# Encoder with Fourier mixing, grouped-query attention, a gated layer and MLPs

A Trainium2 kernel in raw Bass, and a series of changes to it. Each change is traced through the code, then its result is given.

The sync queue loads weight units into two slots of `raw`, the gpsimd queue splits each into a high and a low part in `wsp`, and the tensor queue multiplies them with high and low parts of the activations into `ps`. Attention runs six heads as two groups of three loop trips, each trip walking nine row tiles. For every tile the tensor queue writes scores to `ps` banks 0 to 3, the vector queue takes the row maximum, the scalar queue applies Exp, the vector queue scales `prob`, and the tensor queue transposes it; once for every three tiles it multiplies by the values. Order between queues comes from counting semaphores such as `a_s`, `a_nb`, `a_exp`, `a_p` and `a_t`. Waits inside loops use counts built from the trip, in attention through `n0` for tiles and `m0` for output pieces.

## The inputs

The reference program's inputs, by name, type and shape:

~~~text
x: float32 [1, 1024, 1024]
meta_tokens: float32 [16, 1024]
mix_norm_gain: float32 [2, 1024]
ab_w_in: float32 [1, 1024, 1536]
ab_q_gain: float32 [1, 128]
ab_k_gain: float32 [1, 128]
ab_w_out: float32 [1, 1024, 1024]
c_w_in: float32 [1, 1024, 5120]
c_lb_logits: float32 [2, 2, 1024]
c_o_gain: float32 [1, 1024]
c_w_out: float32 [1, 1024, 1024]
mlp_norm_gain: float32 [2, 1024]
mlp_w1: float32 [2, 1024, 4096]
mlp_w2: float32 [2, 4096, 1024]
final_norm_gain: float32 [1024]
~~~

## The kernel

This version passes the check below. Parts that the changes do not touch are left out, as marked.

~~~python
from contextlib import ExitStack
import numpy as np
import concourse.bass as bass
from concourse import mybir
F32 = mybir.dt.float32
F32R = mybir.dt.float32r
U8 = mybir.dt.uint8
ALU = mybir.AluOpType
ACT = mybir.ActivationFunctionType
AX = mybir.AxisListType
P = 128
D_MODEL = 1024
KT = D_MODEL // P
N_META = 16
SEQ = 1024
TOK = N_META + SEQ
CB = 348
T = 3 * CB
TT = T // 9
EPS = 1e-6
GRID_W = 64
NQ, NKV, HD = 6, 2, 128
GRP = NQ // NKV
D_FOURIER = 256
FG = 64
D_IN_AB = D_FOURIER + (NQ + 2 * NKV) * HD
HALF = TOK // 2
DN = 105
DM = 261
NH = 8
D_IN_C = 5 * D_MODEL
FF = 4 * D_MODEL
CH = 4
NCH = FF // (CH * P)
SROWS = 82
SB = 260
SLOTS = (6, 7, 0, 1, 2, 3, 4, 5)
def in_block(chunk):
    return (0, N_META) if chunk == 0 else (N_META + (chunk - 1) * P, P)
def level_span(lv):
    m = LEVELS[lv - 1]
    return (0, TOK, m) if m < N_META else (N_META, SEQ, m)
ROUNDS = ((1, 2, 3, 4), (5, 6, 7, 8), (0,))
LEVELS = (1, 2, 4, 8, 16, 32, 64)
def encoder(nc, x, meta, mix_gain, ab_w_in, q_gain, k_gain, ab_w_out, c_w_in, lb_logits, o_gain,
# ... lines 46 to 48 left out
    with ctx:
        base = 16512
        row = T * 4
        def at(name, shape, dt, offset):
            return nc.alloc_sbuf_tensor_at(name, shape, dt, offset=base + offset, align_bytes=4)
# ... lines 54 to 125 left out
        ps = ctx.enter_context(nc.psum_tensor("ps", [P, 8, 512], F32))
        def sem(name):
            return ctx.enter_context(nc.semaphore(name))
# ... lines 129 to 134 left out
        h_mk = sem("masks_converted")
        c_sp, c_dve = sem("carrier_sp"), sem("carrier_dve")
        w_land = [sem("unit_landed0"), sem("unit_landed1")]
        w_high = sem("unit_high")
        w_split = sem("unit_split")
        w_used = sem("unit_used")
        z_ready = sem("out_ready")
# ... lines 142 to 148 left out
        g_lba = sem("lower_bound_exp")
        v_init = sem("dve_init")
        n_hi = sem("x_high")
        n_lo = sem("x_low")
# ... lines 153 to 181 left out
        a_ql = sem("q_low")
        a_s = sem("scores_ready")
        a_nb = sem("exp_bias_ready")
        a_exp = sem("exp_done")
        a_p = sem("probs_ready")
        a_t = sem("probs_transposed")
        a_ph = sem("probs_high")
        a_pl = sem("probs_low")
        a_pv = sem("attn_ready")
        a_ev = sem("attn_copied")
        m_h = sem("mix_high")
        m_l = sem("mix_low")
# ... lines 194 to 233 left out
        U_HG, E_HG = 84, 116
        U_MLP1, E_MLP1 = 132, 228
        HG_LAST = E_HG + 104
        AB_COLS = (0, 1, 10, 11, 8, 9, 2, 3, 4, 5, 6, 7)
        NORM_COL = (0, 16, 8, 24, 32)
        OG, QG, KG, LB = 40, 48, 49, 50
        def pieces(a):
            return a.rearrange("p (a b) -> p a b", b=CB)
        def outp(s):
            return ps[:, 3 * s:3 * s + 3, 0:CB]
        def hg_unit(hd, j):
            return U_HG + 9 + (hd - 1) * 6 + j
        def hg_out(hd, j):
            return E_HG + 10 + (hd - 1) * 14 + j
        def paired(t, t0, n, m):
            return bass.AP(tensor=t[:].tensor, offset=t0, ap=[[2 * T, P], [2 * m, n // (2 * m)], [T + m, 2], [1, m]])
        @block.sync
        def _(sp):
            x_rows = x[0]
            nc.sync.dma_start(ident[:], identity).then_inc(s_const, 16)
            small_rows = ((mix_gain, 0, 16), (mlp_gain, 16, 16), (final_gain, 32, 8), (o_gain, 40, 8),
                          (q_gain, 48, 1), (k_gain, 49, 1), (lb_logits, 50, 32))
            for src, r0, n in small_rows:
                nc.sync.dma_start(srow[r0:r0 + n, :], src).then_inc(s_rows, 16)
            nc.sync.dma_start(xst[0:N_META, 0, :], meta).then_inc(s_x[0], 16)
            for i in range(1, 9):
                nc.sync.dma_start(xst[:, i, :], x_rows[(i - 1) * P:i * P, :]).then_inc(s_x[i], 16)
            def load(unit, slot, dst, src, first=False):
                if not first:
                    sp.wait_ge(w_split, unit - 1)
                    nc.sync.sem_inc(c_sp, 1)
                nc.sync.dma_start(dst(raw[:, slot, :]), src).then_inc(w_land[slot], 16)
            def k8(a):
                return a.rearrange("p (k n) -> p k n", k=KT)
            def k4(a):
                return a.rearrange("p (k n) -> p k n", k=CH)
            def flat(a):
                return a
            v_in = ab_w_in.rearrange("(k p) n -> p k n", p=P)
            for j, col in enumerate(AB_COLS):
                load(U_MIX0 + j, j % 2, k8, v_in[:, :, col * P:(col + 1) * P], first=j < 2)
                if j == 1:
                    nc.sync.dma_start(dftf[:], dft_feat).then_inc(s_tab, 16)
                    nc.sync.dma_start(sint[:], sin_tab).then_inc(s_tab, 16)
                    for c in range(2):
                        nc.sync.dma_start(tabs[0:DN, c, 0:4, :], dft_tok[c, 0:4 * DN].rearrange("(j p) m -> p j m", p=DN)).then_inc(s_tab, 16)
                        nc.sync.dma_start(tabs[0:HALF + 1 - 4 * DN, c, 4, :], dft_tok[c, 4 * DN:HALF + 1]).then_inc(s_tab, 16)
            v_out = ab_w_out.rearrange("(k p) n -> p k n", p=P)
            for j in range(8):
                load(U_OUT0 + j, j % 2, k8, v_out[:, :, j * P:(j + 1) * P])
            def mlp(layer, u0):
                v1 = w1[layer].rearrange("(k p) n -> p k n", p=P)
                v2 = w2[layer].rearrange("(c k p) n -> p c k n", p=P, k=CH)
                def up(c, u):
                    for j in range(CH):
                        load(u + j, j % 2, k8, v1[:, :, bass.ds(c * (CH * P) + j * P, P)])
                def down(c, u):
                    for j in range(CH):
                        load(u + j, j % 2, k4, v2[:, c, :, j * 2 * P:(j + 1) * 2 * P] if isinstance(c, int)
                             else v2[:, bass.ds(c, 1), :, j * 2 * P:(j + 1) * 2 * P].rearrange("p o k n -> p (o k) n"))
                up(0, u0)
                with sp.Fori(0, 3) as i:
                    up(i * 2 + 1, i * 16 + (u0 + 4))
                    down(i * 2, i * 16 + (u0 + 8))
# ... lines 298 to 304 left out
            def head_in(unit, slot, section, hd):
                load(unit, slot, k8, v_c[:, :, section, bass.ds(hd * P, P)])
            def head_out(unit, slot, hd):
                load(unit, slot, flat, c_w_out[bass.ds(hd * P, P), :])
            for j, section in enumerate((1, 2, 0, 3)):
                head_in(U_HG + j, j % 2, section, 0)
            sp.wait_ge(z_ready, E_HG)
            nc.sync.dma_start(mskf[:], masks).then_inc(s_msk, 16)
            for j, section in enumerate((1, 2, 0, 3)):
                head_in(U_HG + 4 + j, j % 2, section, 1)
            head_in(U_HG + 8, 0, 4, 0)
            def head_loads(hd):
                u = hg_unit(hd, 0)
                for j, (section, of) in enumerate(((1, 1), (2, 1), (0, 1), (None, -1), (3, 1), (4, 0))):
                    if section is None:
                        head_out(u + j, (j + 1) % 2, hd - 1)
                    else:
                        head_in(u + j, (j + 1) % 2, section, hd + of)
            with sp.Fori(1, 7) as hd:
                head_loads(hd)
            head_out(U_HG + 45, 1, 6)
# ... lines 326 to 328 left out
            for i in range(8):
                for half in range(2):
                    sp.wait_ge(e_d if half == 0 else e_a, i + 1)
                    nc.sync.dma_start(out[0, i * P:(i + 1) * P, half * 512:(half + 1) * 512],
                                      ost[:, i, half * 512:(half + 1) * 512]).then_inc(s_out, 16)
            sp.wait_ge(s_out, 16 * 16)
        @block.gpsimd
        def _(pool):
            one = ones[:, 0:1].to_broadcast([P, 1024])
            def split(unit, slot, n_slot, first=False):
                pool.wait_ge(w_land[slot], n_slot)
                if not first:
                    pool.wait_ge(w_used, unit - 1)
                nc.gpsimd.tensor_tensor(wsp[:, slot, 0, :], raw[:, slot, :], one, ALU.mult).then_inc(w_high, 1)
                pool.wait_ge(w_high, unit + 1)
                nc.gpsimd.tensor_tensor(wsp[:, slot, 1, :], raw[:, slot, :], wsp[:, slot, 0, :], ALU.subtract).then_inc(w_split, 1)
            pool.wait_ge(v_init, 1)
            for u in range(2):
                split(u, u % 2, 16, first=True)
# ... lines 348 to 351 left out
        def _(act):
            A = nc.scalar.activation
# ... lines 354 to 357 left out
            def finish(n, k, split=True):
                if n:
                    act.wait_ge(z_free, (E_OUT0, E_MLP0 + 88, HG_LAST, E_MLP1 + 88)[n - 1] + k + 1)
                else:
                    act.wait_ge(t_dve, 9)
                if split:
                    A(xh[:, k, :], h[:, k, :], ACT.Copy, scale=small[:, NORM_COL[n] + k:NORM_COL[n] + k + 1]).then_inc(n_hi, 1)
                if k >= 3:
                    act.wait_ge(n_ssq, 7 * n + k - 2)
                A(ssq[:] if k == 0 else tmp[:, k % 2, :], h[:, k, :], ACT.Square).then_inc(n_sq, 1)
            def norm(n):
                act.wait_ge(n_sum, n + 1)
                A(stat[0:TT, 0, :], ps[0:TT, 6, 0:9], ACT.Sqrt, bias=eps[0:TT, :], scale=1.0 / D_MODEL).then_inc(n_sd, 1)
                for c in range(3):
                    act.wait_ge(n_bc, 3 * n + c + 1)
                    A(rms[:, c * CB:(c + 1) * CB], ps[:, (7, 6, 7)[c], 0:CB], ACT.Copy).then_inc(n_rc, 1)
# ... lines 374 to 391 left out
                    act.wait_ge(r_kp, 3 * jj)
                elif jj > 2:
                    act.wait_ge(r_ss, jj - 2)
                A(y[:, 5, :], tmp[:, jj % 2, :], ACT.Square).then_inc(r_sq, 1)
                if jj < 2:
                    if jj == 1:
                        act.wait_ge(r_k, 1)
                    for c in range(3):
                        act.wait_ge(r_kp, 3 * jj + c + 1)
                        A(y[:, 4, c * CB:(c + 1) * CB], ps[:, (6, 7, 6)[c], 0:CB], ACT.Sqrt, bias=eps[:, :], scale=1.0 / HD).then_inc(r_kq, 1)
                    act.wait_ge(r_k, jj + 1)
                    A(kh[:, jj, :], tmp[:, jj % 2, :], ACT.Copy).then_inc(r_kh, 1)
            act.wait_ge(r_ss, 6)
            A(qsc[0:TT, :, :], ps[0:TT, 7, 0:96].rearrange("p (h c) -> p h c", c=16)[:, :, 0:9], ACT.Sqrt,
              bias=eps[0:TT, :], scale=1.0 / HD).then_inc(r_qr, 1)
            for g in range(5):
                n = min(4, 18 - 4 * g)
                act.wait_ge(av_t, g + 1)
                A(vth[0:TT, 4 * g:4 * g + n, :], ps[0:TT, g, 0:n * P].rearrange("p (a b) -> p a b", b=P), ACT.Copy).then_inc(av_h, 1)
            def attend(hd, hh, kv):
                n0 = hh * 9 + kv * 27
                if not (kv == 0 and isinstance(hh, int)):
                    act.wait_ge(a_s, n0)
                A(qh[:], y[:, bass.ds(hd, 1), :].rearrange("p o t -> p (o t)"), ACT.Copy).then_inc(a_qh, 1)
                for i in range(9):
                    act.wait_ge(a_nb, n0 + (i + 1))
                    if i == 0:
                        act.wait_ge(a_t, n0)
                    else:
                        act.wait_ge(a_t, n0 + (i - 1))
                    A(prob[0:TT, i % 2, 0:TOK].rearrange("p (a b) -> p a b", b=SB), ps[0:TT, 0:4, 0:SB], ACT.Exp,
                      bias=amax[0:TT, 2 * (i % 2) + 1:2 * (i % 2) + 2], scale=qsc[0:TT, bass.ds(hd, 1), i:i + 1].rearrange("p a b -> p (a b)"),
                      accum_out=amax[0:TT, 4:5]).then_inc(a_exp, 1)
                    if i:
                        high(n0, i - 1)
                high(n0, 8)
            def high(n0, i):
                act.wait_ge(a_t, n0 + (i + 1))
                for b in range(3):
                    ins = A(pth[0:TT, 3 * b:3 * b + 3, (i % 3) * TT:(i % 3 + 1) * TT], ps[0:TT, 4 + b, 0:3 * TT].rearrange("p (a b) -> p a b", b=TT), ACT.Copy)
                ins.then_inc(a_ph, 1)
            act.wait_ge(r_qs, 1)
            for kv in range(2):
                with act.Fori(0, 3) as hh:
                    attend(hh + 3 * kv, hh, kv)
            for k in range(8):
                if k == 0:
                    act.wait_ge(a_ev, 18)
                A(mh[:, SLOTS[k], :], y[:, SLOTS[k], :], ACT.Copy).then_inc(m_h, 1)
            for k in range(KT):
                finish(1, k)
            norm(1)
            def hidden(e, l, c0, j):
                act.wait_ge(z_free, e + (j + 1))
                A(tmp[:, j % 2, :], tmp[:, j % 2, :], ACT.Square).then_inc(l_s, 1)
                act.wait_ge(l_s, l + (j + 1))
                A(ah[:, c0, j, :], tmp[:, j % 2, :], ACT.Copy).then_inc(l_h, 1)
            def mlp(layer, e0, n_next, split):
                l0 = 32 * layer
                for j in range(CH):
                    hidden(e0, l0, 0, j)
                with act.Fori(0, 3) as i:
                    for b in range(2):
                        for j in range(CH):
                            hidden(i * 24 + (e0 + 4 + 12 * b), i * 8 + (l0 + 4 + 4 * b), (b + 1) % 2, j)
                for j in range(CH):
                    hidden(e0 + 76, l0 + 28, 1, j)
                for k in range(KT):
# ... lines 460 to 462 left out
            def gates(hd):
                for d in range(2):
                    A(zf[:, d, 0:TOK], zf[:, d, 0:TOK], ACT.Sigmoid).then_inc(h_sg, 1)
                A(zq[:, 0:TOK], zq[:, 0:TOK], ACT.Silu).then_inc(h_sg, 1)
            def o_copy(hd):
                for r, group in enumerate(ROUNDS):
                    t0, n = in_block(group[0])
                    n *= len(group)
                    act.wait_ge(h_o, 3 * hd + (r + 1))
                    A(tmp[:, 0, t0:t0 + n], ps[:, 6 + r % 2, 0:n], ACT.Copy).then_inc(h_oe, 1)
                act.wait_ge(h_oe, 3 * hd + 3)
                A(sqo[:], tmp[:, 0, :], ACT.Square).then_inc(h_osq, 1)
            def o_norm(hd):
                act.wait_ge(h_os, hd + 1)
                A(stat[0:TT, 0, :], ps[0:TT, 7, 0:9], ACT.Sqrt, bias=eps[0:TT, :], scale=1.0 / P).then_inc(h_sd, 1)
                A(tmp[:, 1, :], tmp[:, 1, :], ACT.Silu).then_inc(h_gt, 1)
                act.wait_ge(h_og, hd + 1)
                A(oh[:], tmp[:, 0, :], ACT.Copy).then_inc(h_oh, 1)
            def v_copy(hd):
                for r, group in enumerate(ROUNDS):
                    c0, n, rows = group[0], len(group), in_block(group[0])[1]
                    act.wait_ge(h_vt, 3 * hd + (r + 1))
                    A(vt[0:rows, c0:c0 + n, :], ps[0:rows, 6 + r % 2, 0:n * P].rearrange("p (a b) -> p a b", b=P), ACT.Copy).then_inc(h_ve, 1)
            def pair_keys(hd, lv):
                if lv == 1:
                    act.wait_ge(h_tr, hd + 1)
                else:
                    act.wait_ge(h_uk, 7 * hd + (lv - 1))
                t0, n, m = level_span(lv)
                for s in range(2):
                    src, dst = (a.rearrange("p (b s j) -> p b s j", s=2, j=m)[:, :, s, :] for a in (kk[:, s, t0:t0 + n], kp[:, t0:t0 + n]))
                    ins = A(dst, src, ACT.Copy)
                ins.then_inc(h_kh, 1)
# ... lines 496 to 510 left out
            def iteration(hd, prev):
                act.wait_ge(z_free, hg_out(hd, 0) if prev else E_HG + 4)
                gates(hd)
                if prev:
                    o_copy(hd - 1)
                    o_norm(hd - 1)
                v_copy(hd)
                for lv in range(1, 8):
                    pair_keys(hd, lv)
                state_parts(hd)
# ... lines 521 to 530 left out
            for i in range(8):
                act.wait_ge(e_t, 8 + i + 1)
                A(ost[:, i, 512:1024], ps[:, (8 + i) % 8, :], ACT.Copy).then_inc(e_a, 1)
        @block.vector
        def _(dve):
            V = nc.vector
            steps = [0]
            def done(ins, loop=None):
                steps[0] += 1
                ins.then_inc(chain, 1)
                dve.wait_ge(chain, steps[0] if loop is None else loop + steps[0])
            V.memset(ones[:], 1.0).then_inc(v_init, 1)
            V.memset(eps[:], EPS)
            V.memset(h[:, :, TOK:T], 0.0)
# ... lines 545 to 563 left out
            def finish(n, k, split=True):
                if split:
                    dve.wait_ge(n_hi, 8 * n + k + 1)
                    V.scalar_tensor_tensor(xl[:, k, :], h[:, k, :], small[:, NORM_COL[n] + k:NORM_COL[n] + k + 1], xh[:, k, :],
                                           ALU.mult, ALU.subtract).then_inc(n_lo, 1)
                if k:
                    dve.wait_ge(n_sq, 8 * n + k + 1)
                    if k > 1:
                        dve.wait_ge(n_ssq, 7 * n + k - 1)
                    V.tensor_tensor(ssq[:], ssq[:], tmp[:, k % 2, :], ALU.add).then_inc(n_ssq, 1)
            def norm(n):
                dve.wait_ge(n_sd, n + 1)
                V.reciprocal(stat[0:TT, 1, :], stat[0:TT, 0, :]).then_inc(n_rs, 1)
                dve.wait_ge(n_rs, n + 1)
                for i in range(9):
                    ins = V.tensor_scalar(tmp[0:TT, 0, i * TT:(i + 1) * TT], ident[0:TT, 0:TT], stat[0:TT, 1, i:i + 1], None, ALU.mult)
                ins.then_inc(n_dg, 1)
                dve.wait_ge(n_rc, 3 * n + 3)
# ... lines 582 to 601 left out
            for ft in range(2):
                dve.wait_ge(f_b, 2 * ft + 2)
                for hm in range(2):
                    c = ps[:, ((5, 6), (1, 2))[ft][hm], :]
                    s = bsin[:, ft, hm, :]
                    m0, n = hm * DM, DM - hm
                    V.tensor_tensor(y[:, 6 + ft, m0:m0 + n], c[:, 0:n], s[:, 0:n], ALU.subtract)
                    lo = 1 - hm
                    hi = n - hm
                    first = TOK - m0 - lo
                    ins = V.tensor_tensor(y[:, 6 + ft, first:first - (hi - lo):-1], c[:, lo:hi], s[:, lo:hi], ALU.add)
                V.memset(y[:, 6 + ft, TOK:T], 0.0).then_inc(f_y, 1)
# ... lines 614 to 642 left out
            V.tensor_scalar(qsc[0:TT, :, :], qsc[0:TT, :, :], float(HD) ** -0.5, None, ALU.mult).then_inc(r_qs, 1)
            dve.wait_ge(r_qs, 1)
            V.memset(prob[:, :, TOK:T], 0.0)
            for g in range(5):
                n = min(4, 18 - 4 * g)
                dve.wait_ge(av_h, g + 1)
                V.tensor_tensor(vtl[0:TT, 4 * g:4 * g + n, :], ps[0:TT, g, 0:n * P].rearrange("p (a b) -> p a b", b=P),
                                vth[0:TT, 4 * g:4 * g + n, :], ALU.subtract).then_inc(av_l, 1)
            def low(n0, i):
                dve.wait_ge(a_ph, n0 + (i + 1))
                for b in range(3):
                    dst = ptl[0:TT, 3 * b:3 * b + 3, (i % 3) * TT:(i % 3 + 1) * TT]
                    src = pth[0:TT, 3 * b:3 * b + 3, (i % 3) * TT:(i % 3 + 1) * TT]
                    ins = V.tensor_tensor(dst, ps[0:TT, 4 + b, 0:3 * TT].rearrange("p (a b) -> p a b", b=TT), src, ALU.subtract)
                ins.then_inc(a_pl, 1)
            def out_copy(hd, m0, j):
                dve.wait_ge(a_pv, m0 + (j + 1))
                nc.vector.sem_inc(c_dve, 1)
                V.tensor_copy(y[:, bass.ds(hd, 1), j * CB:(j + 1) * CB].rearrange("p o t -> p (o t)"), ps[:, 7, 0:CB]).then_inc(a_ev, 1)
            def attend(hd, hh, kv, loop):
                n0 = hh * 9 + kv * 27
                m0 = hh * 3 + kv * 9
                dve.wait_ge(a_qh, hh + (3 * kv + 1))
                dve.wait_ge(a_s, n0)
                V.tensor_tensor(ql[:], y[:, bass.ds(hd, 1), :].rearrange("p o t -> p (o t)"), qh[:], ALU.subtract).then_inc(a_ql, 1)
                dve.wait_ge(a_ql, hh + (3 * kv + 1))
                for i in range(9):
                    mx, nb = amax[0:TT, 2 * (i % 2):2 * (i % 2) + 1], amax[0:TT, 2 * (i % 2) + 1:2 * (i % 2) + 2]
                    dve.wait_ge(a_s, n0 + (i + 1))
                    done(V.tensor_reduce(mx, ps[0:TT, 0:4, 0:SB], AX.XY, ALU.max), loop)
                    V.tensor_scalar(nb, mx, qsc[0:TT, bass.ds(hd, 1), i:i + 1].rearrange("p a b -> p (a b)"), -1.0, ALU.mult, ALU.mult).then_inc(a_nb, 1)
                    dve.wait_ge(a_exp, n0 + (i + 1))
                    done(V.reciprocal(amax[0:TT, 5:6], amax[0:TT, 4:5]), loop)
                    V.tensor_scalar(prob[0:TT, i % 2, 0:TOK], prob[0:TT, i % 2, 0:TOK], amax[0:TT, 5:6], None, ALU.mult).then_inc(a_p, 1)
                    if i:
                        low(n0, i - 1)
                    if i in (4, 7):
                        out_copy(hd, m0, i // 3 - 1)
                low(n0, 8)
                out_copy(hd, m0, 2)
            for kv in range(2):
                first = steps[0]
                with dve.Fori(0, 3) as hh:
                    steps[0] = first
                    attend(hh + 3 * kv, hh, kv, hh * 18)
                steps[0] = first + 3 * 18
            for k in range(8):
                dve.wait_ge(m_h, k + 1)
                if k == 0:
                    dve.wait_ge(a_ev, 18)
                V.tensor_tensor(ml[:, SLOTS[k], :], y[:, SLOTS[k], :], mh[:, SLOTS[k], :], ALU.subtract).then_inc(m_l, 1)
            def add(e, s, k):
                dve.wait_ge(z_ready, e + 1)
                return V.tensor_tensor(pieces(h[:, k, :]), pieces(h[:, k, :]), outp(s), ALU.add).then_inc(z_free, 1)
            for k in range(KT):
                add(E_OUT0 + k, k % 2, k)
                finish(1, k)
            norm(1)
            def relu(e, s, l, j):
                dve.wait_ge(z_ready, e + 1)
                if not isinstance(l, int) or l + j >= 2:
                    dve.wait_ge(l_l, l + (j - 1))
                V.scalar_tensor_tensor(pieces(tmp[:, j % 2, :]), outp(s), 0.0, pieces(rms[:]), ALU.max, ALU.mult).then_inc(z_free, 1)
            def hid_low(l, c0, j):
                dve.wait_ge(l_h, l + (j + 1))
                V.tensor_tensor(al[:, c0, j, :], tmp[:, j % 2, :], ah[:, c0, j, :], ALU.subtract).then_inc(l_l, 1)
            def up(e, l, c0):
                for j in range(CH):
                    relu(e + j, j % 2, l, j)
                    if j:
                        hid_low(l, c0, j - 1)
                hid_low(l, c0, CH - 1)
            def down(e):
                for k in range(KT):
                    add(e + k, k % 2, k)
# ... lines 718 to 730 left out
            mlp(0, E_MLP0, 2, True)
            def store(dst, e, s, count=1):
                dve.wait_ge(z_ready, e + 1)
                V.tensor_tensor(pieces(dst), outp(s), pieces(rms[:]), ALU.mult).then_inc(z_free, count)
            for j, dst in enumerate((zf[:, 0, :], zf[:, 1, :], zq[:], zi[:])):
                store(dst, E_HG + j, j % 2)
# ... lines 737 to 749 left out
            def transform(hd, prev, loop):
                dve.wait_ge(h_sg, 3 * hd + 3)
                if prev:
                    dve.wait_ge(h_ch, hd)
                for d in range(2):
                    ins = V.tensor_scalar(fd[:, d, 0:TOK], zf[:, d, 0:TOK], lbt[:, 1, bass.ds(hd + 8 * d, 1)], lbt[:, 0, bass.ds(hd + 8 * d, 1)],
                                          ALU.mult, ALU.add)
                done(ins, loop)
                if prev:
                    dve.wait_ge(h_o, 3 * hd)
                done(V.tensor_scalar(kk[:, 0, 0:TOK], fd[:, 0, 0:TOK], -1.0, 1.0, ALU.mult, ALU.add), loop)
                done(V.tensor_scalar(kk[:, 1, 0:TOK], fd[:, 1, 0:TOK], -1.0, 1.0, ALU.mult, ALU.add), loop)
                V.tensor_tensor(zf[:, 1, 0:TOK], kk[:, 0, 0:TOK], kk[:, 1, 0:TOK], ALU.add)
                V.tensor_tensor(qq[:, 0, 0:TOK], zq[:, 0:TOK], fd[:, 1, 0:TOK], ALU.mult)
                V.tensor_tensor(qq[:, 1, 0:TOK], zq[:, 0:TOK], fd[:, 0, 0:TOK], ALU.mult).then_inc(h_tr, 1)
            def merge(hd, lv):
                r0 = 3 * lv if lv < 5 else 15 + 2 * (lv - 5)
                for r, group in enumerate(ROUNDS[:3 if lv < 5 else 2]):
                    c0, n, rows = group[0], len(group), in_block(group[0])[1]
                    dve.wait_ge(h_lv, 21 * hd + (r0 + r + 1))
                    nc.vector.sem_inc(c_dve, 1)
                    bank = ps[0:rows, 6 + (r0 + r) % 2, 0:n * P].rearrange("p (a b) -> p a b", b=P)[:, :, 0:rows]
                    mask = msk[0:rows, lv:lv + 1, 0:rows]
                    if n > 1:
                        mask = mask.to_broadcast([rows, n, rows])
                    V.copy_predicated(aa[0:rows, c0:c0 + n, 0:rows], mask, bank).then_inc(h_le, 1)
            def update(hd, lv):
                t0, n, m = level_span(lv)
                def halves(a):
                    v = a[:, t0:t0 + n].rearrange("p (b s j) -> p b s j", s=2, j=m)
                    return v[:, :, 0, :], v[:, :, 1, :]
                def total(a, s):
                    v = a[:, t0:t0 + n].rearrange("p (b s j) -> p b s j", s=2, j=m)[:, :, s, 0:1]
                    return v if m == 1 else v.to_broadcast([P, n // (2 * m), m])
                qb1, qf2 = halves(qq[:, 0, :])[0], halves(qq[:, 1, :])[1]
                kf1, kb2 = halves(kk[:, 0, :])[0], halves(kk[:, 1, :])[1]
                V.tensor_tensor(kf1, kf1, total(fd[:, 0, :], 1), ALU.mult)
                V.tensor_tensor(kb2, kb2, total(fd[:, 1, :], 0), ALU.mult).then_inc(h_uk, 1)
                V.tensor_tensor(qf2, qf2, total(fd[:, 0, :], 0), ALU.mult)
                V.tensor_tensor(qb1, qb1, total(fd[:, 1, :], 1), ALU.mult).then_inc(h_uq, 1)
                dve.wait_ge(h_uq, 7 * hd + lv)
# ... lines 791 to 793 left out
            def o_diag(hd):
                dve.wait_ge(h_sd, hd + 1)
                V.reciprocal(stat[0:TT, 1, :], stat[0:TT, 0, :]).then_inc(h_rs, 1)
                dve.wait_ge(h_rs, hd + 1)
                for i in range(9):
                    ins = V.tensor_scalar(dgo[0:TT, i * TT:(i + 1) * TT], ident[0:TT, 0:TT], stat[0:TT, 1, i:i + 1], None, ALU.mult)
                ins.then_inc(h_dg, 1)
# ... lines 801 to 812 left out
            def iteration(hd, prev, nxt, loop):
                if prev and nxt:
                    e_ff, e_q, e_out, e_i, e_gate = (hg_out(hd, j) for j in (0, 2, 3, 11, 12))
                elif nxt:
# ... lines 817 to 854 left out
                update(hd, 7)
                store(tmp[:, 1, :], e_gate, 0, count=2)
            V.memset(tmp[:, 0, TOK:T], 0.0)
            iteration(0, False, True, None)
# ... lines 859 to 875 left out
            for i in range(8):
                dve.wait_ge(e_t, i + 1)
                V.tensor_copy(ost[:, i, 0:512], ps[:, i % 8, :]).then_inc(e_d, 1)
        @block.tensor
        def _(pe):
            M = nc.tensor.matmul
            pe.wait_ge(s_const, 16)
            for i in range(9):
                t0, n = in_block(i)
                pe.wait_ge(s_x[i], 16)
                for half in range(2):
# ... lines 887 to 889 left out
                    for k in range(4):
                        ins = nc.tensor.transpose(ps[:, g % 8, k * P:k * P + n], xst[0:n, i, (4 * half + k) * P:(4 * half + k + 1) * P], ident[0:n, 0:n])
                    ins.then_inc(t_rdy, 1)
            pe.wait_ge(s_rows, 112)
            pe.wait_ge(t_act, 9)
            nc.tensor.transpose(ps[:, 3, 0:SROWS], srow[0:SROWS, :], ident[0:SROWS, 0:SROWS]).then_inc(g_rdy, 1)
            pe.wait_ge(t_dve, 9)
            pe.wait_ge(g_cp, 1)
            def blocks(s, w, xa, xb, ks, first, last, ready=None, opens=True):
                for k in ks:
                    if ready is not None:
                        ready(k)
                    for a, b in ((0, xa), (0, xb), (1, xa)):
                        for c in range(3):
                            ins = M(ps[:, 3 * s + c, 0:CB], w(a, k), b(k)[:, c * CB:(c + 1) * CB],
                                    start=(k == first and a == 0 and b is xa), stop=(k == last and a == 1))
                            if opens:
                                ins.then_inc(w_used, 1)
                                opens = False
                return ins
            def unit(u, slot, e, s, xa, xb, ready=None, gap=None, count=1, cuts=(4,)):
                pe.wait_ge(w_split, u + 1)
                if not (isinstance(e, int) and e < 2):
                    pe.wait_ge(z_free, e - 1)
                cuts = (0, *cuts, KT) if gap else (0, KT)
                for a, b in zip(cuts, cuts[1:]):
                    ins = blocks(s, lambda part, k: wsp[:, slot, part, k * P:(k + 1) * P], xa, xb, range(a, b), 0, KT - 1, ready,
                                 opens=(a == 0 and not (isinstance(u, int) and u == 0)))
                    if b < KT:
                        gap[cuts.index(b) - 1]()
                ins.then_inc(z_ready, count)
            def hx(k):
                return xh[:, k, :]
            def lx(k):
                return xl[:, k, :]
            def x_ready(n):
                def wait(k):
                    pe.wait_ge(n_hi, 8 * n + k + 1)
                    pe.wait_ge(n_lo, 8 * n + k + 1)
                return wait
            def sums(src, bank):
                for i in range(9):
                    ins = M(ps[0:TT, bank, i:i + 1], src[:, i * TT:(i + 1) * TT], ones[:, 0:1], start=True, stop=True)
                return ins
            def norm_sum(n):
                pe.wait_ge(n_ssq, 7 * n + 7)
                sums(ssq, 6).then_inc(n_sum, 1)
            def norm_bcast(n):
                pe.wait_ge(n_dg, n + 1)
                for c in range(3):
                    if c == 2:
                        pe.wait_ge(n_rc, 3 * n + 1)
                    M(ps[:, (7, 6, 7)[c], 0:CB], ones[0:TT, :], tmp[0:TT, 0, c * CB:(c + 1) * CB], start=True, stop=True).then_inc(n_bc, 1)
# ... lines 943 to 967 left out
            def k_sums(jj):
                pe.wait_ge(r_sq, jj + 1)
                for c in range(3):
                    if 3 * jj + c >= 2:
                        pe.wait_ge(r_kq, (1, 0, 1)[c] + 3 * jj if c == 2 else 3 * jj)
                    M(ps[:, (6, 7, 6)[c], 0:CB], ones[:], y[:, 5, c * CB:(c + 1) * CB], start=True, stop=True).then_inc(r_kp, 1)
            def q_sums(jj):
                pe.wait_ge(r_sq, jj + 1)
                pe.wait_ge(r_kq, 6)
                for i in range(9):
                    c = (jj - 2) * 16 + i
                    ins = M(ps[0:TT, 7, c:c + 1], y[:, 5, i * TT:(i + 1) * TT], ones[:, 0:1], start=True, stop=True)
                ins.then_inc(r_ss, 1)
            pe.wait_ge(f_y, 2)
            for jj in range(8):
                unit(4 + jj, jj % 2, 4 + jj, jj % 2, hx, lx)
                if jj:
                    (k_sums if jj <= 2 else q_sums)(jj - 1)
            q_sums(7)
            pe.wait_ge(z_free, 12)
            for idx in range(18):
                ins = nc.tensor.transpose(ps[0:TT, idx // 4, (idx % 4) * P:(idx % 4 + 1) * P], vf[:, idx // 9, (idx % 9) * TT:(idx % 9 + 1) * TT], ident[:])
                if idx % 4 == 3 or idx == 17:
                    ins.then_inc(av_t, 1)
            pe.wait_ge(av_l, 5)
            pe.wait_ge(r_kl, 2)
            pe.wait_ge(r_qr, 1)
            def attend(hh, kv):
                n0 = hh * 9 + kv * 27
                m0 = hh * 3 + kv * 9
                def scores(i):
                    pe.wait_ge(a_exp, n0 + i)
                    for a, b, start, stop in ((qh, kh, True, False), (qh, kl, False, False), (ql, kh, False, True)):
                        for c in range(4):
                            ins = M(ps[0:TT, c, 0:SB], a[:, i * TT:(i + 1) * TT], b[:, kv, c * SB:(c + 1) * SB], start=start, stop=stop)
                    ins.then_inc(a_s, 1)
                def turn(i):
                    pe.wait_ge(a_p, n0 + (i + 1))
                    pe.wait_ge(a_pl, n0 + i)
                    for j in range(9):
                        ins = nc.tensor.transpose(ps[0:TT, 4 + j // 3, (j % 3) * TT:(j % 3 + 1) * TT], prob[0:TT, i % 2, j * TT:(j + 1) * TT], ident[0:TT, 0:TT])
                    ins.then_inc(a_t, 1)
                def values(j):
                    pe.wait_ge(a_pl, n0 + (3 * j + 3))
                    pe.wait_ge(a_ev, m0 + j)
                    for c in range(9):
                        for a, b in ((vth, pth), (vth, ptl), (vtl, pth)):
                            ins = M(ps[:, 7, 0:CB], a[0:TT, kv * 9 + c, :], b[0:TT, c, :], start=(c == 0 and a is vth and b is pth),
                                    stop=(c == 8 and a is vtl))
                    ins.then_inc(a_pv, 1)
                pe.wait_ge(a_ql, hh + (3 * kv + 1))
                for i in range(9):
                    scores(i)
                    if i in (4, 7):
                        values(i // 3 - 1)
                    if i:
                        turn(i - 1)
                turn(8)
                values(2)
            for kv in range(2):
                with pe.Fori(0, 3) as hh:
                    attend(hh, kv)
            def m_ready(k):
                pe.wait_ge(m_h, k + 1)
                pe.wait_ge(m_l, k + 1)
            pe.wait_ge(a_ev, 18)
            for j in range(8):
                unit(U_OUT0 + j, j % 2, E_OUT0 + j, j % 2, lambda k: mh[:, SLOTS[k], :], lambda k: ml[:, SLOTS[k], :],
                     m_ready if j == 0 else None)
            def up(u, e, c0, ready=None, n=None):
                for j in range(CH):
                    unit(u + j, j % 2, e + j, j % 2, hx, lx, ready if j == 0 else None,
                         gap=[lambda: norm_bcast(n)] if (n and j == 1) else None)
                    if n and j == 0:
                        norm_sum(n)
            def down(u, e, l, c0):
                pe.wait_ge(l_l, l + CH)
                for j in range(CH):
                    pe.wait_ge(w_split, u + (j + 1))
                    for b in range(2):
                        pe.wait_ge(z_free, e + (2 * j + b - 1))
                        ins = blocks(b, lambda part, k: wsp[:, j % 2, part, k * 256 + b * P:k * 256 + (b + 1) * P],
                                     lambda k: ah[:, c0, k, :], lambda k: al[:, c0, k, :], range(CH), 0, CH - 1,
                                     opens=(b == 0))
                        ins.then_inc(z_ready, 1)
            def mlp(layer, u0, e0, n):
                l0 = 32 * layer
                up(u0, e0, 0, x_ready(n), n)
                with pe.Fori(0, 3) as i:
                    for b in range(2):
                        up(i * 16 + (u0 + 4 + 8 * b), i * 24 + (e0 + 4 + 12 * b), (b + 1) % 2)
                        down(i * 16 + (u0 + 8 + 8 * b), i * 24 + (e0 + 8 + 12 * b), i * 8 + (l0 + 4 * b), b)
                up(u0 + 52, e0 + 76, 1)
                down(u0 + 56, e0 + 80, l0 + 24, 0)
                down(u0 + 60, e0 + 88, l0 + 28, 1)
# ... lines 1063 to 1078 left out
            def o_sum(hd):
                pe.wait_ge(h_osq, hd + 1)
                sums(sqo, 7).then_inc(h_os, 1)
            def o_bcast(hd):
                pe.wait_ge(h_dg, hd + 1)
                for c in range(3):
                    if c == 2:
                        pe.wait_ge(h_bm, 3 * hd + 1)
                    M(ps[:, 6 + c % 2, 0:CB], ones[0:TT, :], dgo[0:TT, c * CB:(c + 1) * CB], start=True, stop=True).then_inc(h_bc, 1)
            def v_turn(hd, prev):
                if prev:
                    pe.wait_ge(h_bm, 3 * hd)
                for r, group in enumerate(ROUNDS):
                    if r == 2:
                        pe.wait_ge(h_ve, 3 * hd + 1)
                    for a, c in enumerate(group):
                        t0, n = in_block(c)
                        ins = nc.tensor.transpose(ps[0:n, 6 + r % 2, a * P:(a + 1) * P], zi[:, t0:t0 + n], ident[:])
                    ins.then_inc(h_vt, 1)
            def level(hd, lv):
# ... lines 1099 to 1117 left out
            K_ROUNDS = ((0, (0, 1, 2, 3)), (0, (4, 5, 6, 7)), (1, (1, 2, 3, 4)), (1, (5, 6, 7, 8)))
            def k_turn(hd):
                pe.wait_ge(h_up, 7 * hd + 7)
                pe.wait_ge(h_le, 21 * hd + 21)
                for r, (d, group) in enumerate(K_ROUNDS):
                    if r >= 2:
                        pe.wait_ge(h_ke, 4 * hd + (r - 1))
                    for a, c in enumerate(group):
                        t0, n = in_block(c)
                        ins = nc.tensor.transpose(ps[0:n, 6 + r % 2, a * P:(a + 1) * P], kk[:, d, t0:t0 + n], ident[:])
                    ins.then_inc(h_kt, 1)
            def state_products(hd):
                pe.wait_ge(h_ke, 4 * hd + 4)
                for r, (d, group) in enumerate(K_ROUNDS):
                    if r >= 2:
                        pe.wait_ge(h_de, 4 * hd + (r - 1))
                    for a, c in enumerate(group):
                        n = in_block(c)[1]
                        ins = M(ps[:, 6 + r % 2, a * P:(a + 1) * P], kt[0:n, d, c, :], vt[0:n, c, :], start=True, stop=True)
                    ins.then_inc(h_ds, 1)
            def out_blocks(u, slot, e, s0, hd, after=()):
                pe.wait_ge(w_split, u + 1)
                pe.wait_ge(h_oh, hd + 1)
                pe.wait_ge(h_ol, hd + 1)
                for k in range(KT):
                    pe.wait_ge(z_free, e + (k - 1))
                    ins = blocks((k + s0) % 2, lambda part, _: wsp[:, slot, part, k * P:(k + 1) * P], lambda _: oh, lambda _: ol, (0,), 0, 0, opens=(k == 0))
                    ins.then_inc(z_ready, 1)
                    if k == 3 and after:
                        after[0]()
            def iteration(hd, prev, nxt):
                if prev and nxt:
                    u = hg_unit(hd, 0)
                    us = [(u + j, (j + 1) % 2) for j in range(6)]
# ... lines 1152 to 1186 left out
                level(hd, 7)
                unit(*us[5], e[5], 0, hx, lx, gap=[lambda: k_turn(hd)], count=2)
                state_products(hd)
            for j in range(4):
# ... lines 1191 to 1207 left out
            for half in range(2):
                pe.wait_ge(e_x, 4 * half + 4)
                for i in range(8):
# ... lines 1211 to 1213 left out
                    for k in range(4):
                        ins = nc.tensor.transpose(ps[:, i, k * P:(k + 1) * P], xo[:, 4 * half + k, t0:t0 + P], ident[:])
                    ins.then_inc(e_t, 1)
def shape_constants():
# ... lines 1218 to 1243 left out
def kernel(x, meta_tokens, mix_norm_gain, ab_w_in, ab_q_gain, ab_k_gain, ab_w_out, c_w_in, c_lb_logits, c_o_gain,
# ... lines 1245 to 1258 left out
    args = {k: nc.dram_tensor(f"in_{k}", v.shape, mybir.dt.from_np(v.dtype), kind="ExternalInput").ap() for k, v in arrays.items()}
    out = nc.dram_tensor("out", (1, SEQ, D_MODEL), F32, kind="ExternalOutput").ap()
# ... lines 1261 to 1264 left out
~~~

## The check

Each version is built for the chip and then run in the instruction-level simulator with its race detector on. The run must end, and the outputs must be finite and agree with the reference within bounds. A version can fail by a data race (a PSUM bank conflict among them), a semaphore race, a deadlock, NaN or inf, wrong values, a read of memory that it has not written, or a refusal by the build. The simulator fills memory that was never written with NaN and refuses most reads of bytes that still belong to an earlier tile.

## Change 1, to the kernel above

~~~diff
--- before.py
+++ after.py
@@ -431,6 +431,8 @@
                     ins = A(pth[0:TT, 3 * b:3 * b + 3, (i % 3) * TT:(i % 3 + 1) * TT], ps[0:TT, 4 + b, 0:3 * TT].rearrange("p (a b) -> p a b", b=TT), ACT.Copy)
                 ins.then_inc(a_ph, 1)
             act.wait_ge(r_qs, 1)
+            for count in (a_exp, a_ph):
+                nc.scalar.sem_inc(count, 1)
             for kv in range(2):
                 with act.Fori(0, 3) as hh:
                     attend(hh + 3 * kv, hh, kv)
@@ -993,8 +995,8 @@
             pe.wait_ge(r_kl, 2)
             pe.wait_ge(r_qr, 1)
             def attend(hh, kv):
-                n0 = hh * 9 + kv * 27
-                m0 = hh * 3 + kv * 9
+                n0 = hh * 9 + (kv * 27 + 1)
+                m0 = hh * 3 + (kv * 9 + 1)
                 def scores(i):
                     pe.wait_ge(a_exp, n0 + i)
                     for a, b, start, stop in ((qh, kh, True, False), (qh, kl, False, False), (ql, kh, False, True)):
@@ -1030,7 +1032,7 @@
             def m_ready(k):
                 pe.wait_ge(m_h, k + 1)
                 pe.wait_ge(m_l, k + 1)
-            pe.wait_ge(a_ev, 18)
+            pe.wait_ge(a_ev, 19)
             for j in range(8):
                 unit(U_OUT0 + j, j % 2, E_OUT0 + j, j % 2, lambda k: mh[:, SLOTS[k], :], lambda k: ml[:, SLOTS[k], :],
                      m_ready if j == 0 else None)
~~~

The change raises a_exp and a_ph by one on the scalar queue before its attention loops, adds one to n0 and m0 in the tensor queue's attend, and raises that queue's a_ev wait to 19. Two things are to be checked: whether a_p, a_pl and a_ev reach every count the tensor queue waits for, and whether the vector queue's a_exp and a_ph waits pass only after the work they guard.

The vector queue alone raises a_p, a_pl and a_ev: 54 scalings, 54 calls of `low`, 18 of `out_copy`. The tensor queue's last pass has n0 = 46, so its `turn(8)` asks a_p for 55. A circle closes sooner, in the first pass at i = 4: `values(0)` waits for a_ev at m0 + 0 = 1, a_ev is first raised by `out_copy` with j = 0, and that call waits for a_pv at 1, which `values(0)` raises.

In the first pass the vector queue keeps n0 = 0. At i = 0 it computes `nb`, then meets `dve.wait_ge(a_exp, n0 + (i + 1))`, a count of 1. The scalar queue's sem_inc gave that 1 before its qh copy, for which the vector queue has already waited. So the reciprocal follows `nb` directly and reads `amax[0:TT, 4:5]`. That column is the Exp's `accum_out`. The Exp starts only once `nb` has raised a_nb, and it must sum 1040 elements per row first.

The reciprocal therefore reads an amax column that has not been written. This happens at i = 0, ahead of the circle at i = 4.

Verdict: it reads memory that it has not written, or goes out of bounds.

Result: the version read memory that it had not written, or went out of bounds.

~~~text
RuntimeError: Attempt to read data for sbuf tensor amax_64 (id: 21) accessed memory that's uninitialized
~~~

## Change 2, to the kernel above

~~~diff
--- before.py
+++ after.py
@@ -431,6 +431,8 @@
                     ins = A(pth[0:TT, 3 * b:3 * b + 3, (i % 3) * TT:(i % 3 + 1) * TT], ps[0:TT, 4 + b, 0:3 * TT].rearrange("p (a b) -> p a b", b=TT), ACT.Copy)
                 ins.then_inc(a_ph, 1)
             act.wait_ge(r_qs, 1)
+            for count in (a_exp, a_ph):
+                nc.scalar.sem_inc(count, 1)
             for kv in range(2):
                 with act.Fori(0, 3) as hh:
                     attend(hh + 3 * kv, hh, kv)
@@ -689,7 +691,7 @@
             for k in range(8):
                 dve.wait_ge(m_h, k + 1)
                 if k == 0:
-                    dve.wait_ge(a_ev, 18)
+                    dve.wait_ge(a_ev, 19)
                 V.tensor_tensor(ml[:, SLOTS[k], :], y[:, SLOTS[k], :], mh[:, SLOTS[k], :], ALU.subtract).then_inc(m_l, 1)
             def add(e, s, k):
                 dve.wait_ge(z_ready, e + 1)
@@ -1024,13 +1026,15 @@
                         turn(i - 1)
                 turn(8)
                 values(2)
+            for count in (a_s, a_t, a_pv):
+                nc.tensor.sem_inc(count, 1)
             for kv in range(2):
                 with pe.Fori(0, 3) as hh:
                     attend(hh, kv)
             def m_ready(k):
                 pe.wait_ge(m_h, k + 1)
                 pe.wait_ge(m_l, k + 1)
-            pe.wait_ge(a_ev, 18)
+            pe.wait_ge(a_ev, 19)
             for j in range(8):
                 unit(U_OUT0 + j, j % 2, E_OUT0 + j, j % 2, lambda k: mh[:, SLOTS[k], :], lambda k: ml[:, SLOTS[k], :],
                      m_ready if j == 0 else None)
~~~

The change adds one to a_exp and a_ph on the scalar queue and to a_s, a_t and a_pv on the tensor queue before the attention loops, and raises two a_ev waits to 19. Two things are to be checked: whether a_ev reaches 19 by the out_copy calls, and whether each wait on the five raised counters passes only after the instruction whose result it guards.

`out_copy` raises a_ev three times per attend, at i = 4, at i = 7 and after `low(n0, 8)`. Six attends give 18, and no sem_inc is added for a_ev. The vector queue's wait before `ml` and the tensor queue's wait before the U_OUT0 units both ask for 19, so neither could pass. Both stand after the attention loops.

The raised counters fail in the first pass. The tensor queue makes a_s 1 before its loops, then waits for a_ql at 1. The vector queue raises a_ql with the `ql` subtract and itself waits for a_ql at 1. From there both go on. The tensor queue enters `scores(0)`, whose wait on a_exp is for 0, and begins writing bank 0. The vector queue meets `dve.wait_ge(a_s, n0 + (i + 1))`, a count of 1 that is already there, and its `tensor_reduce` reads banks 0 to 3.

The wait that should hold the reduce until `scores(0)` has finished was met before the first matmul was issued. Nothing else orders the write and the read of bank 0 on partitions 0 to 115, so they race long before the waits for 19.

Verdict: it fails with a data race.

Result: the version failed with a data race.

~~~text
PsumBankConflict: PSUM bank conflict (core 0): DVE READ(ps) and the earlier PE WRITE(ps) both use PSUM bank 0, partitions 0-31, and nothing orders them: the earlier instruction is PE instruction #1088 and engine DVE is only synchronized with PE instructions through #1087. Two engines may not access one 2048-byte PSUM bank within the same 32-partition quadrant at the same time, reads included and whether or not their bytes overlap (here partitions 0-115 on PE and 0-115 on DVE): the bank is one single-ported RAM per partition and the hardware does not arbitrate. On trn2 the NEFF runs to completion and NRT reports TRAINIUM_NC_ERROR_TYPE_PSUM_COLLISION (NRT_EXEC_COMPLETED_WITH_ERR, code 1004), a colliding read can return corrupted data and a colliding Activation or DVE write is mostly dropped; measured for every pairing of a PE write, an Activation read or write and a DVE read or write in one block, clean across quadrants and across banks. Order the two with a semaphore wait, or put them on different banks. (neuron-cc's scheduler fences such pairs, in a pass concourse does not run; Tile serializes the accesses to each PSUM bank.)
[cut]
~~~

## Change 3, to the kernel above

~~~diff
--- before.py
+++ after.py
@@ -409,9 +409,8 @@
                 act.wait_ge(av_t, g + 1)
                 A(vth[0:TT, 4 * g:4 * g + n, :], ps[0:TT, g, 0:n * P].rearrange("p (a b) -> p a b", b=P), ACT.Copy).then_inc(av_h, 1)
             def attend(hd, hh, kv):
-                n0 = hh * 9 + kv * 27
-                if not (kv == 0 and isinstance(hh, int)):
-                    act.wait_ge(a_s, n0)
+                n0 = hh * 9 + (kv * 27 + 1)
+                act.wait_ge(a_s, n0)
                 A(qh[:], y[:, bass.ds(hd, 1), :].rearrange("p o t -> p (o t)"), ACT.Copy).then_inc(a_qh, 1)
                 for i in range(9):
                     act.wait_ge(a_nb, n0 + (i + 1))
@@ -431,12 +430,14 @@
                     ins = A(pth[0:TT, 3 * b:3 * b + 3, (i % 3) * TT:(i % 3 + 1) * TT], ps[0:TT, 4 + b, 0:3 * TT].rearrange("p (a b) -> p a b", b=TT), ACT.Copy)
                 ins.then_inc(a_ph, 1)
             act.wait_ge(r_qs, 1)
+            for count in (a_exp, a_ph):
+                nc.scalar.sem_inc(count, 1)
             for kv in range(2):
                 with act.Fori(0, 3) as hh:
                     attend(hh + 3 * kv, hh, kv)
             for k in range(8):
                 if k == 0:
-                    act.wait_ge(a_ev, 18)
+                    act.wait_ge(a_ev, 19)
                 A(mh[:, SLOTS[k], :], y[:, SLOTS[k], :], ACT.Copy).then_inc(m_h, 1)
             for k in range(KT):
                 finish(1, k)
@@ -660,8 +661,8 @@
                 nc.vector.sem_inc(c_dve, 1)
                 V.tensor_copy(y[:, bass.ds(hd, 1), j * CB:(j + 1) * CB].rearrange("p o t -> p (o t)"), ps[:, 7, 0:CB]).then_inc(a_ev, 1)
             def attend(hd, hh, kv, loop):
-                n0 = hh * 9 + kv * 27
-                m0 = hh * 3 + kv * 9
+                n0 = hh * 9 + (kv * 27 + 1)
+                m0 = hh * 3 + (kv * 9 + 1)
                 dve.wait_ge(a_qh, hh + (3 * kv + 1))
                 dve.wait_ge(a_s, n0)
                 V.tensor_tensor(ql[:], y[:, bass.ds(hd, 1), :].rearrange("p o t -> p (o t)"), qh[:], ALU.subtract).then_inc(a_ql, 1)
@@ -680,6 +681,8 @@
                         out_copy(hd, m0, i // 3 - 1)
                 low(n0, 8)
                 out_copy(hd, m0, 2)
+            for count in (a_nb, a_p, a_pl, a_ev):
+                nc.vector.sem_inc(count, 1)
             for kv in range(2):
                 first = steps[0]
                 with dve.Fori(0, 3) as hh:
@@ -689,7 +692,7 @@
             for k in range(8):
                 dve.wait_ge(m_h, k + 1)
                 if k == 0:
-                    dve.wait_ge(a_ev, 18)
+                    dve.wait_ge(a_ev, 19)
                 V.tensor_tensor(ml[:, SLOTS[k], :], y[:, SLOTS[k], :], mh[:, SLOTS[k], :], ALU.subtract).then_inc(m_l, 1)
             def add(e, s, k):
                 dve.wait_ge(z_ready, e + 1)
@@ -993,8 +996,8 @@
             pe.wait_ge(r_kl, 2)
             pe.wait_ge(r_qr, 1)
             def attend(hh, kv):
-                n0 = hh * 9 + kv * 27
-                m0 = hh * 3 + kv * 9
+                n0 = hh * 9 + (kv * 27 + 1)
+                m0 = hh * 3 + (kv * 9 + 1)
                 def scores(i):
                     pe.wait_ge(a_exp, n0 + i)
                     for a, b, start, stop in ((qh, kh, True, False), (qh, kl, False, False), (ql, kh, False, True)):
@@ -1024,13 +1027,15 @@
                         turn(i - 1)
                 turn(8)
                 values(2)
+            for count in (a_s, a_t, a_pv):
+                nc.tensor.sem_inc(count, 1)
             for kv in range(2):
                 with pe.Fori(0, 3) as hh:
                     attend(hh, kv)
             def m_ready(k):
                 pe.wait_ge(m_h, k + 1)
                 pe.wait_ge(m_l, k + 1)
-            pe.wait_ge(a_ev, 18)
+            pe.wait_ge(a_ev, 19)
             for j in range(8):
                 unit(U_OUT0 + j, j % 2, E_OUT0 + j, j % 2, lambda k: mh[:, SLOTS[k], :], lambda k: ml[:, SLOTS[k], :],
                      m_ready if j == 0 else None)
~~~

The change raises nine attention counters by one on their producing queues before the loops, adds one to n0 in all three attend functions and to m0 in the vector and tensor queues' attend, and waits for a_ev at 19. Two things are to be checked: whether every wait on these nine counters carries the same offset as its counter, and whether the first pass's waits at n0 and m0 can be met without a cycle among the queues.

The scalar queue raises a_exp and a_ph, the vector queue a_nb, a_p, a_pl and a_ev, the tensor queue a_s, a_t and a_pv, once each before the loops. Their waits are built from n0 or m0: a_s, a_nb and a_t on the scalar queue; a_s, a_exp, a_ph and a_pv on the vector queue; a_exp, a_p, a_pl and a_ev on the tensor queue. Both bases now start at 1 on every queue that uses them, so a wait for i + 2 needs i + 1 real increments. All three later a_ev waits ask for 19, which is 1 + 6 × 3. a_qh and a_ql change neither in count nor in wait.

In the first pass the base waits ask for 1: a_s before `qh` and `ql`, a_exp for `scores(0)`, a_t for the first Exp, a_pl for `turn(0)`, a_ev for `values(0)`. The sem_incs alone meet them. Those stand ahead of every attend, behind waits on r_qs, av_h, av_l, r_kl and r_qr, which no attend raises. Then `qh`, `ql`, `scores(0)`, `nb`, Exp, the scaling and `turn(0)` release one another in that order, and no circle forms.

Verdict: it passes the check.

Result: the version passed the check.

## Change 4, to the kernel above

~~~diff
--- before.py
+++ after.py
@@ -680,6 +680,8 @@
                         out_copy(hd, m0, i // 3 - 1)
                 low(n0, 8)
                 out_copy(hd, m0, 2)
+            for count in (a_nb, a_p, a_pl, a_ev):
+                nc.vector.sem_inc(count, 1)
             for kv in range(2):
                 first = steps[0]
                 with dve.Fori(0, 3) as hh:
~~~

The change adds one sem_inc each on a_nb, a_p, a_pl and a_ev in the vector queue before its attention loops. Two things are to be checked: whether the scalar queue's Exp reads its bias in amax only after the vector queue has written it for that i, and whether the tensor queue's turn transposes prob only after the vector queue has scaled it.

The Exp for i = 0 in the first pass waits for a_nb at 1 and a_t at 0. The vector queue's sem_inc already gives a_nb 1, so after the qh copy the Exp is free. Its bias column `amax[0:TT, 1:2]` is written only after the reduce over `scores(0)`, so the Exp can run before bias and scores exist.

`turn(0)` asks a_p for 1 and a_pl for 0. Both are met before any scaling, so it can transpose `prob` unscaled. It stands behind `scores(1)`, which waits for the first Exp, so this fault comes later.

The early Exp also reads banks 0 to 3. Shortly before, the vector queue reads bank 0 in the `vtl` subtract with g = 0. The scalar queue's last real order on the vector queue is `act.wait_ge(r_qs, 1)`, raised ahead of the `vtl` loop. The sem_inc stands behind that loop, but the Trainium skill's page "PSUM — Partial Sum Buffer" states that a sequencer-only increment does not signal completion of earlier engine instructions. Nothing orders the two reads of bank 0, and reads by two engines also collide. This conflict concerns the access itself, before any value is used.

Verdict: it fails with a data race.

Result: the version failed with a data race.

~~~text
PsumBankConflict: PSUM bank conflict (core 0): Activation READ(ps) and the earlier DVE READ(ps) both use PSUM bank 0, partitions 0-31, and nothing orders them: the earlier instruction is DVE instruction #117 and engine Activation is only synchronized with DVE instructions through #115. Two engines may not access one 2048-byte PSUM bank within the same 32-partition quadrant at the same time, reads included and whether or not their bytes overlap (here partitions 0-115 on DVE and 0-115 on Activation): the bank is one single-ported RAM per partition and the hardware does not arbitrate. On trn2 the NEFF runs to completion and NRT reports TRAINIUM_NC_ERROR_TYPE_PSUM_COLLISION (NRT_EXEC_COMPLETED_WITH_ERR, code 1004), a colliding read can return corrupted data and a colliding Activation or DVE write is mostly dropped; measured for every pairing of a PE write, an Activation read or write and a DVE read or write in one block, clean across quadrants and across banks. Order the two with a semaphore wait, or put them on different banks. (neuron-cc's scheduler fences such pairs, in a pass concourse does not run; Tile serializes the accesses to each PSUM bank.)
[cut]
~~~
